# A change to a kernel

A Trainium2 kernel in raw Bass. Each change is traced through the code before it is run; then its result is given, and at the end why.

## The inputs

From the reference program:

~~~python
D_MODEL = 1024
BATCH = 1
SEQ = 512
DEPTH = 2
DEC_BATCH = 8
DEC_SEQ = 1
PAST_LEN = 256
PAGE_SIZE = 128
D_PLE = 256
N_AB_LAYERS = (DEPTH + 1) // 2
N_C_LAYERS = DEPTH // 2
H_A = 8
HD_A = 64
D_A = H_A * HD_A
D_B = D_MODEL - D_A
CONV_B = 3
D_RNN = D_MODEL
N_BLK_C = 8
BS_C = D_RNN // N_BLK_C
CONV_C = 4
LRU_C = 8.0
D_FF = 2816
Q_BLOCK = 128
N_NORMS = 7
EPS = 1e-6
NEG = -1e30
D_IN_AB = 3 * D_A + H_A + 3 * D_B
AB_SPLITS = (D_A, 2 * D_A, 3 * D_A, 3 * D_A + H_A, 3 * D_A + H_A + D_B, 3 * D_A + H_A + 2 * D_B)
kernel_name = 'fox_conv_rglru_hybrid_step'
~~~

The reference program's inputs, by name, type and shape:

~~~text
x_prompt: float32 [1, 512, 1024]
x_sample: float32 [8, 1, 1024]
p_prompt: float32 [2, 1, 512, 256]
p_sample: float32 [2, 8, 1, 256]
cache_k: float32 [20, 1, 128, 8, 64]
cache_v: float32 [20, 1, 128, 8, 64]
cache_logf: float32 [20, 1, 128, 8]
state_conv_b: float32 [8, 1, 2, 512]
state_conv_c: float32 [8, 1, 3, 1024]
state_h_c: float32 [8, 1, 1024]
page_table: int32 [8, 2]
norms: float32 [2, 7, 1024]
ffn1_wi: float32 [2, 1024, 5632]
ffn1_wo: float32 [2, 2816, 1024]
ffn2_wi: float32 [2, 1024, 5632]
ffn2_wo: float32 [2, 2816, 1024]
ple_w_pe: float32 [2, 256, 1024]
ple_w_pg: float32 [2, 1024, 1024]
ab_w_in: float32 [1, 1024, 3080]
ab_b_f: float32 [1, 8]
ab_conv_w: float32 [1, 3, 512]
ab_w_out: float32 [1, 1024, 1024]
c_w_in: float32 [1, 1024, 2048]
c_conv_w: float32 [1, 4, 1024]
c_conv_b: float32 [1, 1024]
c_w_rg: float32 [1, 8, 128, 128]
c_b_rg: float32 [1, 1024]
c_w_ig: float32 [1, 8, 128, 128]
c_b_ig: float32 [1, 1024]
c_lam: float32 [1, 1024]
c_w_out: float32 [1, 1024, 1024]
~~~

## The kernel

This version passes the check below. Parts that the changes do not touch are left out, as marked.

~~~python
import math
from contextlib import ExitStack
import numpy as np
import concourse.bass as bass
from concourse import mybir
F32 = mybir.dt.float32
F32R = mybir.dt.float32r
I32 = mybir.dt.int32
ALU = mybir.AluOpType
ACT = mybir.ActivationFunctionType
AXX = mybir.AxisListType.X
P = 128
D = 1024
KC = D // P
SEQ, DEC = 512, 8
TOK = SEQ + DEC
HALF = TOK // 2
DEPTH = 2
D_FF = 2816
FT = D_FF // P
HID = (14, FT - 14)
HEADS, HD = 8, 64
AC = HEADS * HD // P
D_A = HEADS * HD
CB, CC = 3, 4
LRU_C = 8.0
PLE_K = 256 // P
PAGES, PAGE = 2, 128
PAST = PAGES * PAGE
BH = DEC * HEADS
NN = 7
EPS = 1e-6
NEG = -1e30
QB = SEQ // P
ACCS = 4
UNIT = 2048
RING = 4
STEPS = DEC * PAGES // RING
PARAMS = {}
# ... lines 40 to 45 left out
N_PARAMS = _at
IDENT, MASK, SAME_B, TO_BH, TO_ROWS = 0, P, 2 * P, 2 * P + DEC, 2 * P + DEC + BH
N_CONST = TO_ROWS + AC * P
def decode_step(h):
    return ["dec_s2", "dec_s3", "dec_t", "dec_p", "dec_o0", "dec_o1", "dec_o2", "dec_o3"][h]
B_TILES = {4: [0, 1], 5: [2], 6: [3]}
MIX_HEAD = 7
class Plan:
    def __init__(self):
        self.job, self.units, self.unit, self.last_of, self.size = {}, [], {}, {}, 0
    def add_job(self, name, unit=None):
        self.job[name] = len(self.job)
        if unit is not None:
            self.last_of[unit] = name
    def add_unit(self, name, what):
        size = what[3] * sum(b - a for a, b in what[4])
        self.unit[name] = len(self.units)
        self.units.append((name, self.size, size, what))
        self.size += P * size
    def refills(self):
        return {job: self.unit[u] + 2 for u, job in self.last_of.items() if self.unit[u] + 2 < len(self.units)}
def col(i, n=1):
    return (i * P, (i + n) * P)
# ... lines 69 to 84 left out
    def out_tiles(s, what, ks):
        for m in range(KC):
            pl.add_unit(f"{s}.part{m}", (*what, 0, ks, [col(m)]))
            pl.add_job(f"{s}.part{m}", f"{s}.part{m}")
# ... lines 89 to 99 left out
        for half, k0 in enumerate((0, HID[0])):
# ... lines 101 to 164 left out
        def pair(kind, m):
            pl.add_job(f"{s}.{kind}{m}", f"{s}.{kind}{m}")
            pl.add_job(f"{s}.{kind}{m + 1}", f"{s}.{kind}{m}")
        def gates(m):
            pl.add_unit(f"{s}.ri{m}", ("c_w_ri", 0, 0, 1, [col(2 * m, 4)]))
            for n in (m, m + 1):
                pl.add_job(f"{s}.r{n}", f"{s}.ri{m}")
                pl.add_job(f"{s}.i{n}", f"{s}.ri{m}")
        def gate(m):
            pl.add_unit(f"{s}.gt{m}", ("c_w_in", 0, 0, KC, [col(m, 2)]))
            pair("gt", m)
# ... lines 176 to 195 left out
PLAN = make_plan()
SUBS = 4 * DEPTH
POSTS = [s for s in range(SUBS) if s % 4]
IS_FFN = lambda s: s % 2 == 0
S_AB, S_C = 1, 5
def trunk(nc, weights, params_d, const_d, x_d, p_d, kpages_d, vpages_d, lfpages_d, table_d,
          y_o, k_o, v_o, logf_o, cx_o, cbstate_o, xr_o, ccstate_o, h_o):
    J, U = PLAN.job, PLAN.unit
    REFILL = PLAN.refills()
# ... lines 205 to 207 left out
    with ctx:
        def sb(name, shape, dt=F32):
            return ctx.enter_context(nc.sbuf_tensor(name, shape, dt))
        def sem(name):
            return ctx.enter_context(nc.semaphore(name))
        def overlay(*groups):
            made, most = [], 0
            for group in groups:
                with ExitStack() as own:
                    made += [own.enter_context(nc.sbuf_tensor(n, s, dt)) for n, s, dt in group]
                    most = max(most, sum(4 * math.prod(s[1:]) for _, s, _ in group))
            sb("under_" + groups[0][0][0], [P, (most + 63) // 4])
            return made
# ... lines 221 to 234 left out
        rs_post = sb("rs_post", [P, TOK])
        xsum = sb("xsum", [P, TOK])
        ysum = sb("ysum", [P, TOK])
        xsq = [sb(f"xsq{i}", [P, TOK]) for i in range(2)]
        ysq = [sb(f"ysq{i}", [P, TOK]) for i in range(2)]
        t = [sb(f"t{i}", [P, TOK]) for i in range(2)]
# ... lines 241 to 276 left out
        acc = [ctx.enter_context(nc.psum_tensor(f"acc{i}", [P, 2, 512], F32)) for i in range(ACCS)]
        def par(name, i=0, n=1, parts=P):
            at = PARAMS[name][0] + i
            return params[0:parts, at:at + n]
        def gain(s, which, c, scaled=False):
            src = half_norm if scaled else params
            at = ((s // 4) * NN + which) * KC + c
            return src[:, at:at + 1]
        def pre_gain(s, c):
            return gain(s, (0, 2, 4, 6)[s % 4], c)
        def post_gain(s, c):
            return gain(s, (None, 1, 3, 5)[s % 4], c, scaled=IS_FFN(s - 1))
        def mixed_of(c, early, late):
            return early[:, c, :] if c < 4 else late[:, c, :]
        def gate_buffers(c):
            return (ysq[1], xsq[0], xsq[1]) if c % 2 == 0 else (t[0], t[1], rs_post)
        def cols(ap, half):
            return ap[:, half * HALF:(half + 1) * HALF]
        def two(ap):
            return ap.rearrange("p (a n) -> p a n", a=2)
        def half_of(ap, half):
            return ap[:, :, half * HALF:(half + 1) * HALF]
        def both(ap, half):
            return cols(ap, half).unsqueeze(1).broadcast_to([P, 2, HALF])
        def acc_of(name):
            return acc[J[name] % ACCS]
        def tile_of(j):
            return acc[j % ACCS][:, :, 0:HALF]
# ... lines 305 to 320 left out
        ysq_ready, ysum_added = sem("ysq_ready"), sem("ysum_added")
        xsq_ready, xsum_added = sem("xsq_ready"), sem("xsum_added")
        t_ready, x_ready, ple_x = sem("t_ready"), sem("x_ready"), sem("ple_x")
        acth_ready, actl_ready = sem("acth_ready"), sem("actl_ready")
        silu_ready, h_ready = sem("silu_ready"), sem("h_ready")
        hidh_ready, hidl_ready = sem("hidh_ready"), sem("hidl_ready")
        ph_ready, pl_ready, sig_ready, pe_t = sem("ph_ready"), sem("pl_ready"), sem("sig_ready"), sem("pe_t")
        y_stored = sem("y_stored")
        stored = sem("stored")
        f_z, f_exp, f_log, f_ch = sem("f_z"), sem("f_exp"), sem("f_log"), sem("f_ch")
        ch_hi_ready, ch_lo_ready, ident_ready = sem("ch_hi_ready"), sem("ch_lo_ready"), sem("ident_ready")
        scores_ready, exp_ready, probs_ready = sem("scores_ready"), sem("exp_ready"), sem("probs_ready")
        cx_made, cx_ready, bcx_ready = sem("cx_made"), sem("cx_ready"), sem("bcx_ready")
        mixh_ready, mixl_ready = sem("mixh_ready"), sem("mixl_ready")
        qbd_zero, qbd_ready, kqbd_ready = sem("qbd_zero"), sem("qbd_ready"), sem("kqbd_ready")
        dscores_ready, dexp_ready, dprobs_ready = sem("dscores_ready"), sem("dexp_ready"), sem("dprobs_ready")
        xc_ready, xch_ready, xcl_ready = sem("xc_ready"), sem("xch_ready"), sem("xcl_ready")
        tail_ready = sem("tail_ready")
        tr_done, a_done, a2_ready, ti_ready = sem("tr_done"), sem("a_done"), sem("a2_ready"), sem("ti_ready")
        v_ready, xi_ready, root_ready, gelu_ready = sem("v_ready"), sem("xi_ready"), sem("root_ready"), sem("gelu_ready")
        u_ready = sem("u_ready")
        hs_ready, hg_ready = sem("hs_ready"), sem("hg_ready")
        dve_order, act_order = sem("dve_order"), sem("act_order")
        block = ctx.enter_context(nc.Block())
        def across(s):
            return REFILL[f"{s - 1}.out67.1"]
        ACROSS = [across(s) for s in POSTS]
        def wait_job(eng, name_or_j):
            j = J[name_or_j] if isinstance(name_or_j, str) else name_or_j
            eng.wait_ge(acc_ready, j + 1)
        def wait_drained(eng, name):
            eng.wait_ge(drained[J[name] % ACCS], J[name] // ACCS + 1)
        def drains(ins, name):
            ins.then_inc(drained[J[name] % ACCS], 1)
        stat_order = [f"{s}.{w}" for s in range(SUBS) for w in ("post0", "post1", "pre0", "pre1", "pre")
                      if f"{s}.{w}" in J]
        def rs_count(name):
            return stat_order.index(name) + 1
        def x_count(s, half, c):
            return 2 * KC * POSTS.index(s) + KC * half + c + 1
        def act_count(s, half, c):
            return sum(2 * KC if n % 4 else KC for n in range(s)) + KC * half + c + 1
        def added_count(s, half, c):
            return sum(2 * (KC - 1) if n % 4 else KC - 1 for n in range(s)) + (KC - 1) * half + c
        def ysum_count(s, n):
            return 9 * POSTS.index(s) + n
        def wait_first(eng, s, i):
            for half in range(2):
                wait_drained(eng, f"{s}.first{i // 2}.{half}")
        @block.sync
        def _(sp):
            sp.dma_start(params[:, :], params_d).then_inc(in_params, 16)
            for i in range(4):
                for n in range(2):
                    at, size = PLAN.units[n][1:3]
                    part = slice(i * size // 4, (i + 1) * size // 4)
                    sp.dma_start(raw[n][:, part], weights[at:at + P * size].rearrange("(p n) -> p n", p=P)[:, part])\
                        .then_inc(quarter_loaded[n][i], 16)
                    c = 2 * i + n
                    sp.dma_start(x[:, c, :], x_d[:, c, :]).then_inc(in_x[c], 16)
            def load(n, slot, size, src):
                sp.wait_ge(lo_ready, n - 1)
                sp.dma_start(raw[slot][:, 0:size], src.rearrange("(p n) -> p n", p=P)).then_inc(raw_loaded[slot], 16)
            n = 2
            while n < n_units:
                _, at, size, _ = PLAN.units[n]
                alike = 1
                while n + alike < n_units and PLAN.units[n + alike][2] == size:
                    alike += 1
                pairs = alike // 2
                if pairs >= 2:
                    with sp.Fori(0, pairs) as i:
                        for e in range(2):
                            load(n + e + 2 * i, (n + e) % 2, size,
                                 weights[bass.ds(at + e * P * size + i * (2 * P * size), P * size)])
                    n += 2 * pairs
                else:
                    load(n, n % 2, size, weights[at:at + P * size])
                    n += 1
            for m in range(KC):
                sp.wait_ge(ple_x, KC * (DEPTH - 1) + m + 1)
                sp.dma_start(y_o[:, m, :], x[:, m, :]).then_inc(y_stored, 16)
            sp.wait_ge(y_stored, 16 * KC)
        @block.gpsimd
        def _(pool):
            pool.memset(mean_of[:, :], 1.0 / D).then_inc(consts_made, 1)
            pool.memset(one[:, :], 1.0).then_inc(consts_made, 1)
            pool.memset(eps[:, :], EPS).then_inc(consts_made, 1)
            pool.dma_start(const[:, :], const_d).then_inc(in_const, 16)
            pool.dma_start(table[:, :], table_d).then_inc(in_table, 16)
            def add_squares(s):
                for c in range(1, KC):
                    pool.wait_ge(xsq_ready, act_count(s, 0, c))
                    if c > 1:
                        pool.wait_ge(xsum_added, added_count(s, 0, c - 1))
                    nc.gpsimd.tensor_tensor(xsum[:, :], xsum[:, :], xsq[c % 2][:, :], ALU.add)\
                        .then_inc(xsum_added, 1)
            def add_half(s, half, c):
                pool.wait_ge(xsq_ready, act_count(s, half, c))
                if c > 1:
                    pool.wait_ge(xsum_added, added_count(s, half, c - 1))
                nc.gpsimd.tensor_tensor(cols(xsum, half), cols(xsum, half), cols(xsq[c % 2], half), ALU.add)\
                    .then_inc(xsum_added, 1)
            def across_split(s, part):
                n = across(s)
                size = PLAN.units[n][2]
                if part:
                    pool.wait_ge(hi_ready, n + 1)
                else:
                    pool.wait_ge(across_hi, POSTS.index(s) + 1)
                at = slice(part * size // 2, (part + 1) * size // 2)
                nc.gpsimd.tensor_tensor(w_lo[n % 2][:, at], raw[n % 2][:, at], w_hi[n % 2][:, at].bitcast(F32),
                                        ALU.subtract).then_inc(lo_ready if part else across_lo, 1)
            def begin(s):
                add_half(s, 0, 1)
                across_split(s, 0)
                add_half(s, 0, 2)
                add_half(s, 0, 3)
                across_split(s, 1)
                for c in range(4, KC):
                    add_half(s, 0, c)
                for c in range(1, KC):
                    add_half(s, 1, c)
            def store(out, src):
                pool.dma_start(out, src).then_inc(stored, 16)
                count[0] += 16
            count = [0]
            for s in range(SUBS):
                if s in POSTS:
                    if s % 4 == 3:
                        wait_job(pool, f"{s - 1}.out67.1")
                        pool.dma_start(p_raw[:, :, :], p_d[s // 4]).then_inc(p_loaded, 16)
                    begin(s)
                else:
                    add_squares(s)
                if s % 4 == 3:
                    pool.wait_ge(ph_ready, s // 4 + 1)
                    nc.gpsimd.tensor_tensor(p_lo[:, :, :], p_raw[:, :, :], p_hi[:, :, :].bitcast(F32),
                                            ALU.subtract).then_inc(pl_ready, 1)
                    if s + 1 < SUBS:
                        for m in range(KC):
                            wait_drained(pool, f"{s}.pe{m}")
                            nc.gpsimd.tensor_tensor(x[:, m, :], x[:, m, :], sig[:, m, :], ALU.add).then_inc(ple_x, 1)
                if s == S_AB:
                    pool.wait_ge(x_ready, x_count(s, 1, KC - 1))
                    nc.gpsimd.memset(qbd[:, :, :, :], 0.0).then_inc(qbd_zero, 1)
                    pool.wait_ge(in_table, 16)
                    def gather(step):
                        src = kpages_d if step < STEPS else vpages_d
                        if step:
                            wait_job(pool, f"{s}.dec_{'so'[(step - 1) // STEPS]}{(step - 1) % STEPS}")
                        for i in range(RING):
                            n = step % STEPS * RING + i
                            page = pool.value_load(table[0:1, n:n + 1], min_val=0, max_val=kpages_d.shape[0] - 1)
                            pool.dma_start(ring[:, i, :], src[bass.ds(page, 1), :, :]
                                           .rearrange("a p n -> (a p) n")).then_inc(ring_loaded, 16)
                    gather(0)
                    for n in range(DEC * PAGES):
                        page = pool.value_load(table[0:1, n:n + 1], min_val=0, max_val=kpages_d.shape[0] - 1)
                        b, g = divmod(n, PAGES)
                        pool.dma_start(dlf[b * HEADS:(b + 1) * HEADS, g * PAGE:(g + 1) * PAGE],
                                       lfpages_d[bass.ds(page, 1), :, :].rearrange("a h n -> (a h) n"))\
                            .then_inc(lf_loaded, 16)
                    gather(1)
                    gather(2)
                    for h in range(HEADS):
                        if h < AC:
                            wait_drained(pool, f"{s}.c{h}")
                            wait_drained(pool, f"{s}.x{h}")
                            nc.gpsimd.tensor_tensor(t[0][:, :], t[0][:, :], t[1][:, :], ALU.mult).then_inc(cx_made, 1)
                        for m in B_TILES.get(h, []):
                            wait_drained(pool, f"{s}.b{m}")
                            nc.gpsimd.tensor_tensor(conv[:, m, :], conv[:, m, :], t[m % 2][:, :], ALU.mult)\
                                .then_inc(bcx_ready, 1)
                        if h in (0, 1, 4, 5, 6):
                            gather(3 + h if h < 2 else 1 + h)
                    wait_drained(pool, f"{s}.k3")
                    store(k_o, k[:, :, :])
                    wait_drained(pool, f"{s}.v3")
                    store(v_o, v[:, :, :])
                    pool.wait_ge(f_log, 1)
                    store(logf_o, logf[:, :])
                    pool.wait_ge(cx_ready, AC)
                    store(cx_o, cx_tail[:, :, :])
                    state = par("state_b", 0, AC * (CB - 1) * DEC).rearrange("p (c j b) -> p c j b", c=AC, j=CB - 1)
                    store(cbstate_o, state[:, :, CB - 2, :])
                    pool.wait_ge(stored, count[0])
                if s == S_C:
                    for c in range(KC):
                        pool.wait_ge(xch_ready, c + 1)
                        nc.gpsimd.tensor_tensor(xc_lo[:, c % 4, :], xi[:, c, :], xc_hi[:, c % 4, :].bitcast(F32),
                                                ALU.subtract).then_inc(xcl_ready, 1)
                    pool.wait_ge(tail_ready, KC)
                    store(xr_o, xr_tail[:, :, :])
                    state = par("state_c", 0, KC * (CC - 1) * DEC)\
                        .rearrange("p (c j) -> p c j", c=KC)
                    store(ccstate_o, state[:, :, DEC:(CC - 1) * DEC])
                    for c in range(KC):
                        pool.wait_ge(root_ready, c + 1)
                        pool.wait_ge(xi_ready, c + 1)
                        nc.gpsimd.tensor_tensor(lru_v[:, c, :], lru_v[:, c, :], xi[:, c, :], ALU.mult)\
                            .then_inc(u_ready, 1)
                    pool.wait_ge(hs_ready, 2 * KC)
                    store(h_o, xi[:, :, SEQ - 1:TOK])
                    pool.wait_ge(stored, count[0])
        @block.scalar
        def _(act):
            order = [0]
            def chained(ins):
                order[0] += 1
                ins.then_inc(act_order, 1)
                act.wait_ge(act_order, order[0])
            def split_hi(n, slot, size, before=None):
                act.wait_ge(raw_loaded[slot], 16 * (n // 2) + 16 if isinstance(n, int) else n)
                if before is not None:
                    act.wait_ge(acc_ready, before + 1)
                nc.scalar.activation(w_hi[slot][:, 0:size], raw[slot][:, 0:size], ACT.Copy).then_inc(hi_ready, 1)
            def refill(n):
                split_hi(n, n % 2, PLAN.units[n][2], last_job[n - 2] if n >= 2 else None)
            def done(name):
                if name in REFILL and REFILL[name] not in ACROSS:
                    refill(REFILL[name])
            def split_quarter(n, i):
                part = slice(i * UNIT // 4, (i + 1) * UNIT // 4)
                act.wait_ge(quarter_loaded[n][i], 16)
                nc.scalar.activation(w_hi[n][:, part], raw[n][:, part], ACT.Copy)\
                    .then_inc(quarter_hi if i < 3 else hi_ready, 1)
            act.wait_ge(consts_made, 3)
# ... lines 549 to 551 left out
            def statistics(name, rs):
                wait_job(act, name)
                drains(nc.scalar.activation(two(rs[:, :]), tile_of(J[name]), ACT.Sqrt, bias=eps[:, 0:1]), name)
            def high(s, c):
# ... lines 556 to 563 left out
                if c >= 3:
                    act.wait_ge(xsum_added, added_count(s, 0, c - 2))
                nc.scalar.activation(xsum[:, :] if c == 0 else xsq[c % 2][:, :], x[:, c, :], ACT.Square)\
                    .then_inc(xsq_ready, 1)
            def begin_whole(s):
                for c in range(1 if s else 0, KC):
# ... lines 570 to 575 left out
            def root(name, rs, half):
                wait_job(act, name)
                drains(nc.scalar.activation(cols(rs, half), acc_of(name)[:, 0, 0:HALF], ACT.Sqrt, bias=eps[:, 0:1]), name)
            def high_half(s, half, c):
                act.wait_ge(x_ready, x_count(s, half, c))
                nc.scalar.activation(cols(act_hi[:, c, :], half), cols(x[:, c, :], half), ACT.Copy,
                                     scale=pre_gain(s, c)).then_inc(acth_ready, 1)
            def square_half(s, half, c):
                if c >= 3:
                    act.wait_ge(xsum_added, added_count(s, half, c - 2))
                nc.scalar.activation(cols(xsum if c == 0 else xsq[c % 2], half), cols(x[:, c, :], half), ACT.Square)\
                    .then_inc(xsq_ready, 1)
            def across_half(s, part):
                n = across(s)
# ... lines 590 to 596 left out
                nc.scalar.activation(w_hi[n % 2][:, at], raw[n % 2][:, at], ACT.Copy)\
                    .then_inc(hi_ready if part else across_hi, 1)
            def begin(s):
                root(f"{s}.post0", rs_post, 0)
                done(f"{s - 1}.out45.1")
                square_pair(s - 1, "out45.1")
                for c in (0, 1):
                    high_half(s, 0, c)
                    square_half(s, 0, c)
                across_half(s, 0)
                for c in (2, 3):
                    high_half(s, 0, c)
                    square_half(s, 0, c)
                across_half(s, 1)
                high_half(s, 0, 4)
                square_pair(s - 1, "out67.1")
                for c in (5, 6, 7):
                    high_half(s, 0, c)
                for c in (4, 5, 6, 7):
                    square_half(s, 0, c)
                root(f"{s}.post1", rs_post, 1)
                for c in range(KC):
                    high_half(s, 1, c)
                    square_half(s, 1, c)
                    if c == 4:
                        root(f"{s}.pre0", rs_pre, 0)
                done(f"{s}.first0.1")
                root(f"{s}.pre1", rs_pre, 1)
                done(f"{s}.first1.1")
                if s % 4 == 3:
                    act.wait_ge(p_loaded, 16 * (s // 4 + 1))
                    nc.scalar.activation(p_hi[:, :, :], p_raw[:, :, :], ACT.Copy).then_inc(ph_ready, 1)
# ... lines 629 to 674 left out
                    def straight(i):
                        for e in range(2):
                            j = k0 + 2 * i + e
                            if j == 0 and s % 4 == 0:
                                done(f"{s}.u0")
                            hidden(s, j - k0, (J[f"{s}.g{j}"] if f"{s}.g{j}" in J else None, tile0 + j), e,
                                   lambda: done(f"{s}.u{j}") if j and f"{s}.u{j}" in J else None)
# ... lines 682 to 700 left out
            def hidden_refill(n, last, i):
                slot = n % 2
                act.wait_ge(raw_loaded[slot], 16 * i + 16 * ((n + 2) // 2 + 1))
                act.wait_ge(acc_ready, ACCS * i + (last + 1))
                nc.scalar.activation(w_hi[slot][:, :], raw[slot][:, :], ACT.Copy).then_inc(hi_ready, 1)
            def attention(s):
                act.wait_ge(f_z, 1)
                chained(nc.scalar.activation(xsq[0][0:HEADS, :], t[0][0:HEADS, :], ACT.Abs))
                nc.scalar.activation(xsq[1][0:HEADS, :], xsq[0][0:HEADS, :], ACT.Exp, scale=-1.0).then_inc(f_exp, 1)
                done(f"{s}.f")
                act.wait_ge(in_const, 16)
# ... lines 712 to 723 left out
                def decay_row(h):
                    name = f"{s}.ck{h}"
                    wait_job(act, name)
                    if h:
                        wait_drained(act, f"{s}.s{h - 1}.2")
                    drains(nc.scalar.activation(ckb[:, :], acc_of(name)[:, 0, :], ACT.Copy), name)
                def exponentials(h):
                    for qb in range(QB):
                        w = (qb + 1) * P
                        act.wait_ge(scores_ready, QB * h + qb + 1)
                        nc.scalar.activation(sc[:, qb, 0:w], sc[:, qb, 0:w], ACT.Exp, bias=nmx[:, qb:qb + 1],
                                             accum_out=den[:, qb:qb + 1]).then_inc(exp_ready, 1)
# ... lines 736 to 773 left out
                def conv_hi(c):
                    if c >= 4:
                        wait_job(act, f"{s}.i{c - 4}")
                    act.wait_ge(xc_ready, c + 1)
                    nc.scalar.activation(xc_hi[:, c % 4, :], xi[:, c, :], ACT.Copy).then_inc(xch_ready, 1)
                    nc.scalar.activation(xr_tail[:, c, :], lru_v[:, c, SEQ - CC + 1:TOK], ACT.Copy)\
                        .then_inc(tail_ready, 1)
# ... lines 781 to 818 left out
                def gelu(c):
                    wait_drained(act, f"{s}.gt{c}")
                    nc.scalar.activation(gt[:, c, :], gt[:, c, :], ACT.Gelu_apprx_tanh).then_inc(gelu_ready, 1)
                def mixed_hi(c):
                    act.wait_ge(hg_ready, c + 1)
                    nc.scalar.activation(mixed_of(c, xc_hi, act_hi), t[c % 2][:, :], ACT.Copy).then_inc(mixh_ready, 1)
# ... lines 825 to 838 left out
                    else:
                        wait_drained(act, f"{s}.gate{m}")
                    nc.scalar.activation(sig[:, m, :], sig[:, m, :], ACT.Sigmoid).then_inc(sig_ready, 1)
                    done(f"{s}.gate{m}")
                    if m == KC - 1 and s + 1 < SUBS:
                        wait_job(act, f"{s}.gate{m}")
                        high(s + 1, 0)
                    if m % 4 == 3:
                        done(f"{s}.pe{m}")
            for s in range(SUBS):
                (begin if s % 4 else begin_whole)(s)
                {S_AB: attention, S_C: recurrent}.get(s, ffn if IS_FFN(s) else ple)(s)
        @block.vector
        def _(dve):
            order = [0]
            def chained(ins):
                order[0] += 1
                ins.then_inc(dve_order, 1)
                dve.wait_ge(dve_order, order[0])
            def split_lo(slot, size, n):
                dve.wait_ge(hi_ready, n + 1)
                nc.vector.tensor_tensor(w_lo[slot][:, 0:size], raw[slot][:, 0:size],
                                        w_hi[slot][:, 0:size].bitcast(F32), ALU.subtract).then_inc(lo_ready, 1)
            def refill(n):
                split_lo(n % 2, PLAN.units[n][2], n)
            def done(name):
                if name in REFILL and REFILL[name] not in ACROSS:
                    refill(REFILL[name])
            def log1p(e, parts, tmp, between=lambda: None):
                a, b = tmp
                chained(nc.vector.tensor_scalar(a, e, 2.0, None, ALU.add))
                chained(nc.vector.reciprocal(a, a))
                chained(nc.vector.tensor_tensor(e, e, a, ALU.mult))
                chained(nc.vector.tensor_tensor(a, e, e, ALU.mult))
                chained(nc.vector.tensor_scalar(b, a, 1.0 / 15, None, ALU.mult))
                for odd in (13, 11, 9, 7, 5, 3):
                    if odd == 7:
                        between()
                    chained(nc.vector.scalar_tensor_tensor(out=b, in0=b, scalar=1.0 / odd, in1=a,
                                                           op0=ALU.add, op1=ALU.mult))
                chained(nc.vector.scalar_tensor_tensor(out=e, in0=b, scalar=1.0, in1=e, op0=ALU.add, op1=ALU.mult))
            def split_quarter(n, i):
                part = slice(i * UNIT // 4, (i + 1) * UNIT // 4)
                if i < 3:
                    dve.wait_ge(quarter_hi, 2 * i + n + 1)
                else:
                    dve.wait_ge(hi_ready, n + 1)
                nc.vector.tensor_tensor(w_lo[n][:, part], raw[n][:, part], w_hi[n][:, part].bitcast(F32),
                                        ALU.subtract).then_inc(quarter_lo if i < 3 else lo_ready, 1)
            dve.wait_ge(in_params, 16)
            nc.vector.tensor_scalar(half_norm[:, :], par("norm", 0, DEPTH * NN * KC), 0.5, None, ALU.mult)\
                .then_inc(half_made, 1)
            dve.wait_ge(nl_act, 1)
            e = lru[:, KC:2 * KC]
            log1p(e, P, (lru[:, 2 * KC:3 * KC], lru[:, 3 * KC:4 * KC]))
            chained(nc.vector.tensor_scalar(lru[:, 0:KC], par("lam", 0, KC), -1.0, 0.0, ALU.mult, ALU.max))
            chained(nc.vector.scalar_tensor_tensor(out=lru[:, 0:KC], in0=e, scalar=2.0, in1=lru[:, 0:KC],
                                                   op0=ALU.mult, op1=ALU.add))
            chained(nc.vector.tensor_scalar(lru[:, KC:2 * KC], lru[:, 0:KC], LRU_C / 2, None, ALU.mult))
            chained(nc.vector.tensor_scalar(lru[:, 0:KC], lru[:, 0:KC], -LRU_C / 2, None, ALU.mult))
            chained(nc.vector.tensor_scalar(lru[:, 2 * KC:3 * KC], par("b_rg", 0, KC), 0.5, None, ALU.mult))
            nc.vector.tensor_scalar(lru[:, 3 * KC:4 * KC], par("b_ig", 0, KC), 0.5, None, ALU.mult)\
                .then_inc(nl_made, 1)
            def low(s, c):
                dve.wait_ge(acth_ready, act_count(s, 0, c))
                nc.vector.scalar_tensor_tensor(out=act_lo[:, c, :], in0=x[:, c, :], scalar=pre_gain(s, c),
                                               in1=act_hi[:, c, :].bitcast(F32), op0=ALU.mult,
                                               op1=ALU.subtract).then_inc(actl_ready, 1)
            def begin_whole(s):
                for c in range(1 if s else 0, KC):
                    if s == 0 and c % 2 == 0:
                        split_quarter(0, c // 2)
                    low(s, c)
                    if s == 0 and c % 2 == 0:
                        split_quarter(1, c // 2)
                wait_drained(dve, f"{s}.pre")
                nc.vector.reciprocal(rs_pre[:, :], rs_pre[:, :]).then_inc(rs_ready, 1)
                dve.wait_ge(rs_ready, rs_count(f"{s}.pre"))
            def invert(name, rs, half):
                wait_drained(dve, name)
                nc.vector.reciprocal(cols(rs, half), cols(rs, half)).then_inc(rs_ready, 1)
                dve.wait_ge(rs_ready, rs_count(name))
            def scale_half(s, half, c):
                nc.vector.scalar_tensor_tensor(out=cols(t[c % 2], half), in0=cols(y[:, c, :], half),
                                               scalar=post_gain(s, c), in1=cols(rs_post, half), op0=ALU.mult,
                                               op1=ALU.mult).then_inc(t_ready, 1)
            def join_half(s, half, c):
                dve.wait_ge(t_ready, x_count(s, half, c))
                nc.vector.tensor_tensor(cols(x[:, c, :], half), cols(x[:, c, :], half), cols(t[c % 2], half), ALU.add)\
                    .then_inc(x_ready, 1)
            def low_half(s, half, c):
                dve.wait_ge(acth_ready, act_count(s, half, c))
                nc.vector.scalar_tensor_tensor(out=cols(act_lo[:, c, :], half), in0=cols(x[:, c, :], half),
                                               scalar=pre_gain(s, c), in1=cols(act_hi[:, c, :], half).bitcast(F32),
                                               op0=ALU.mult, op1=ALU.subtract).then_inc(actl_ready, 1)
            def first_drain(s, u, half):
                name = f"{s}.first{u}.{half}"
                wait_job(dve, name)
                src, rs = tile_of(J[name]), both(rs_pre, half)
                if IS_FFN(s):
                    ins = nc.vector.tensor_tensor(half_of(gu[u], half), src, rs, ALU.mult)
                elif s == S_AB:
                    ins = nc.vector.scalar_tensor_tensor(out=half_of(q[:, 2 * u:2 * u + 2, :], half), in0=src,
                                                         scalar=HD ** -0.5, in1=rs, op0=ALU.mult, op1=ALU.mult)
                else:
                    out = lru_v if s == S_C else sig
                    ins = nc.vector.tensor_tensor(half_of(out[:, 2 * u:2 * u + 2, :], half), src, rs, ALU.mult)
                drains(ins, name)
            def begin(s):
                invert(f"{s}.post0", rs_post, 0)
                dve.wait_ge(half_made, 1)
                out_pair(s - 1, "out45.1")
                scale_half(s, 0, 0)
                scale_half(s, 0, 1)
                join_half(s, 0, 0)
                join_half(s, 0, 1)
                done(f"{s - 1}.out45.1")
                low_half(s, 0, 0)
                add_pair(s - 1, "out45.1")
                for c in range(2, KC):
                    scale_half(s, 0, c)
                    low_half(s, 0, c - 1)
                    join_half(s, 0, c)
                    if c == 4:
                        out_pair(s - 1, "out67.1")
                    if c == 6:
                        add_pair(s - 1, "out67.1")
                low_half(s, 0, KC - 1)
                invert(f"{s}.post1", rs_post, 1)
                scale_half(s, 1, 0)
                for c in range(KC):
                    join_half(s, 1, c)
                    if c < KC - 1:
                        scale_half(s, 1, c + 1)
                    low_half(s, 1, c)
                    if c == 4:
                        invert(f"{s}.pre0", rs_pre, 0)
                        first_drain(s, 0, 0)
                    if c == 6:
                        first_drain(s, 1, 0)
                invert(f"{s}.pre1", rs_pre, 1)
                first_drain(s, 0, 1)
                done(f"{s}.first0.1")
                first_drain(s, 1, 1)
                done(f"{s}.first1.1")
            def scaled(out, name):
                wait_job(dve, name)
                drains(nc.vector.tensor_tensor(two(out), tile_of(J[name]), two(rs_pre[:, :]), ALU.mult), name)
            def hidden(s, j, e, gate, up, tile, unit_lo):
                if gate is not None:
                    for out, (a, wait, _) in ((gs[e], gate), (us[e], up)):
                        dve.wait_ge(acc_ready, wait)
                        nc.vector.tensor_tensor(two(out), acc[a][:, :, 0:HALF], two(rs_pre[:, :]), ALU.mult)\
                            .then_inc(drained[a], 1)
                unit_lo()
                dve.wait_ge(silu_ready, tile + 1)
                if gate is not None:
                    dve.wait_ge(drained[up[0]], up[2])
                else:
                    wait_first(dve, s, 2 * e)
                nc.vector.tensor_tensor(us[e], us[e], gs[e], ALU.mult).then_inc(h_ready, 1)
                dve.wait_ge(h_ready, tile + 1)
                dve.wait_ge(hidh_ready, tile + 1)
                pick = (lambda z: z[:, j, :]) if isinstance(j, int) else \
                    (lambda z: z[:, j, :].rearrange("p a n -> p (a n)"))
                nc.vector.tensor_tensor(pick(hid_lo), us[e], pick(hid_hi).bitcast(F32), ALU.subtract)\
                    .then_inc(hidl_ready, 1)
            def out_pair(s, pair):
                name = f"{s}.{pair}"
                half, at = int(pair[-1]), 6 if pair.startswith("out67") else 4
                out = half_of(y[:, at:at + 2, :], half)
                wait_job(dve, name)
                drains(nc.vector.tensor_tensor(out, tile_of(J[name]), out, ALU.add) if IS_FFN(s) else
                       nc.vector.tensor_copy(out, tile_of(J[name])), name)
            def add_square(s, m):
                dve.wait_ge(ysq_ready, KC * POSTS.index(s + 1) + m + 1)
                if m > 1:
                    dve.wait_ge(ysum_added, ysum_count(s + 1, m - 1))
                nc.vector.tensor_tensor(ysum[:, :], ysum[:, :], ysq[m % 2][:, :], ALU.add).then_inc(ysum_added, 1)
            def add_pair(s, pair):
                half, e = int(pair[-1]), pair.startswith("out67")
                dve.wait_ge(ysq_ready, KC * POSTS.index(s + 1) + 5 + e + 2 * half)
                for i in range(1 if e else 2):
                    dve.wait_ge(ysum_added, ysum_count(s + 1, 3 + 2 * e + 3 * half + i))
                    nc.vector.tensor_tensor(cols(ysum, half), cols(ysum, half), cols(ysq[e], i), ALU.add)\
                        .then_inc(ysum_added, 1)
            def outputs(s):
                for m in range(4):
                    name = f"{s}.out{m}"
                    wait_job(dve, name)
                    out = two(y[:, m, :])
                    drains(nc.vector.tensor_tensor(out, tile_of(J[name]), out, ALU.add) if IS_FFN(s) else
                           nc.vector.tensor_copy(out, tile_of(J[name])), name)
                    if m:
                        add_square(s, m)
                    done(name)
                for pair in ("out45.0", "out67.0"):
                    out_pair(s, pair)
                    add_pair(s, pair)
            def ffn(s):
                tile0 = FT * (s // 2)
                k0 = 0
                for half in range(2):
                    pairs = HID[half] // 2
                    def straight(i):
                        for e in range(2):
                            j = k0 + 2 * i + e
                            if f"{s}.g{j}" not in J:
                                hidden(s, j - k0, e, None, None, tile0 + j, lambda: None)
                                continue
                            g, u = J[f"{s}.g{j}"], J[f"{s}.u{j}"]
                            if j == 0:
                                done(f"{s}.u0")
                            hidden(s, j - k0, e, (g % ACCS, g + 1, g // ACCS + 1), (u % ACCS, u + 1, u // ACCS + 1),
                                   tile0 + j, lambda: done(f"{s}.u{j}") if j else None)
                    first = 0
                    if half == 0:
                        straight(0)
                        first = 1
                    j0 = k0 + 2 * first
                    base = J[f"{s}.g{j0}"]
                    unit = U[f"{s}.in{j0}"]
                    with dve.Fori(0, pairs - 1 - first) as i:
                        for e in range(2):
                            g, u = base + 2 * e, base + 2 * e + 1
                            hidden(s, bass.ds(2 * i + (2 * first + e), 1), e,
                                   (g % ACCS, ACCS * i + (g + 1), None),
                                   (u % ACCS, ACCS * i + (u + 1), i + (u // ACCS + 1)),
                                   2 * i + (tile0 + j0 + e),
                                   lambda: split_lo((unit + e) % 2, UNIT, 2 * i + (unit + e + 2)))
                    straight(pairs - 1)
                    if half == 0:
                        for m in range(KC):
                            name = f"{s}.part{m}"
                            wait_job(dve, name)
                            drains(nc.vector.tensor_copy(two(y[:, m, :]), tile_of(J[name])), name)
# ... lines 1075 to 1077 left out
            def attention(s):
# ... lines 1079 to 1087 left out
                name = f"{s}.f"
                z, mag, e = t[0][0:HEADS, :], xsq[0][0:HEADS, :], xsq[1][0:HEADS, :]
                wait_job(dve, name)
                drains(nc.vector.tensor_tensor(two(z), acc_of(name)[0:HEADS, :, 0:HALF], two(rs_pre[0:HEADS, :]),
# ... lines 1092 to 1097 left out
                def first_keys():
                    for m in (0, 1):
                        scaled(k[:, m, :], f"{s}.k{m}")
                        done(f"{s}.k{m}")
# ... lines 1102 to 1297 left out
                def mixed_lo(c):
                    dve.wait_ge(hg_ready, c + 1)
                    dve.wait_ge(mixh_ready, KC + c + 1)
                    nc.vector.tensor_tensor(mixed_of(c, xc_lo, act_lo), t[c % 2][:, :],
                                            mixed_of(c, xc_hi, act_hi).bitcast(F32), ALU.subtract)\
                        .then_inc(mixl_ready, 1)
# ... lines 1304 to 1349 left out
            for s in range(SUBS):
                (begin if s % 4 else begin_whole)(s)
                {S_AB: attention, S_C: recurrent}.get(s, ffn if IS_FFN(s) else ple)(s)
        @block.tensor
        def _(pe):
            def claim(j, turn=None):
                if turn is not None:
                    pe.wait_ge(drained[j % ACCS], turn)
                elif j >= ACCS:
                    pe.wait_ge(drained[j % ACCS], j // ACCS)
                return acc[j % ACCS]
            def chunk(a, slot, at, hi, lo, first, last, width=P):
                for n, (w, m) in enumerate(((w_hi, hi), (w_hi, lo), (w_lo, hi))):
                    for half in range(2):
                        ins = nc.tensor.matmul(a[0:width, half, 0:HALF], w[slot][:, at:at + width],
                                               m[:, half * HALF:(half + 1) * HALF],
                                               start=first and n == 0, stop=last and n == 2)
                return ins
            def parts(hi, lo):
                return lambda c: (hi[:, c, :], lo[:, c, :])
            act_in = parts(act_hi, act_lo)
            def tile(j, slot, ks, at, inp, turn=None, wait=None, width=P):
                a = claim(j, turn)
                for c in range(ks):
                    if wait is not None:
                        wait(c)
                    ins = chunk(a, slot, at(c), *inp(c), c == 0, c == ks - 1, width)
                ins.then_inc(acc_ready, 1)
            def wait_unit(n):
                pe.wait_ge(lo_ready, n + 1)
            def pair(s, names, unit, ks=KC, tiles=2, inp=None):
                n = U[f"{s}.{unit}"]
                wait_unit(n)
                for i, name in enumerate(names):
                    tile(J[f"{s}.{name}"], n % 2, ks, lambda c: (c * tiles + i) * P, inp or act_in)
            def k_outer(jobs, units, inp, wait_hi, wait_lo, chunks=range(KC), before_last=lambda: None):
                accs = [claim(j) for j in jobs]
                def product(n, c, w, part, start, stop):
                    unit = units[n // 2]
                    at = (2 * c + n % 2) * P
                    for half in range(2):
                        ins = nc.tensor.matmul(accs[n][:, half, 0:HALF], w[unit % 2][:, at:at + P],
                                               part[:, half * HALF:(half + 1) * HALF], start=start, stop=stop)
                    return ins
                def wait_split(c, n, quarter, ready):
                    unit = units[n // 2]
                    if n % 2 == 0:
                        if unit < 2 and c % 2 == 0 and c < 6:
                            pe.wait_ge(quarter, c + n // 2 + 1)
                        elif c == (6 if unit < 2 else chunks[0]):
                            pe.wait_ge(ready, unit + 1)
# ... lines 1401 to 1417 left out
            def mean_half(name, parts):
                a = claim(J[name])
                for i, part in enumerate(parts):
                    ins = nc.tensor.matmul(a[:, 0, 0:HALF], mean_of[:, :], part, start=i == 0,
                                           stop=i == len(parts) - 1)
                ins.then_inc(acc_ready, 1)
            def post(s, half):
                pe.wait_ge(ysum_added, ysum_count(s, 9 if half else 6))
                pe.wait_ge(ysq_ready, KC * POSTS.index(s) + (8 if half else 6))
                mean_half(f"{s}.post{half}", [cols(ysum, half), cols(ysq[1], 1)])
            def pre_half(s, half):
                pe.wait_ge(xsum_added, added_count(s, half, KC - 1))
                mean_half(f"{s}.pre{half}", [cols(xsum, half)])
            def half_pair(name, unit, half, chunks, inp, wait_hi=None, wait_lo=None, before=None, after=None):
                accs = claim(J[name])
                for i, c in enumerate(chunks):
                    if before is not None:
                        before(i)
                    hi, lo = inp(c)
                    hi, lo = cols(hi, half), cols(lo, half)
                    for k, (w, part, wait) in enumerate(((w_hi, hi, wait_hi), (w_lo, hi, None), (w_hi, lo, wait_lo))):
                        if wait is not None:
# ... lines 1440 to 1447 left out
            def last_pairs(s, inp):
# ... lines 1449 to 1455 left out
                half_pair(f"{s}.out67.1", n + 1, 1, range(KC), inp,
                          after=lambda i, ins: ins.then_inc(slot_half_free, 1) if i == 3 else None)
            def begin(s, names, units):
                n = U[f"{s}.{units[0]}"]
                hi = lambda half: lambda c: pe.wait_ge(acth_ready, act_count(s, half, c))
                lo = lambda half: lambda c: pe.wait_ge(actl_ready, act_count(s, half, c))
                def across_ready(c):
                    if c == 0:
                        pe.wait_ge(across_hi, POSTS.index(s) + 1)
                        pe.wait_ge(across_lo, POSTS.index(s) + 1)
                    if c == 4:
                        wait_unit(n + 1)
                wait_unit(n)
                half_pair(f"{s}.first0.0", n, 0, range(KC), act_in, hi(0), lo(0),
                          before=lambda i: post(s, 1) if i == 6 else None)
                half_pair(f"{s}.first1.0", n + 1, 0, range(KC), act_in, before=across_ready)
                half_pair(f"{s}.first0.1", n, 1, range(KC), act_in, hi(1), lo(1),
                          before=lambda i: pre_half(s, 0) if i == 1 else None)
                half_pair(f"{s}.first1.1", n + 1, 1, range(KC), act_in,
                          before=lambda i: pre_half(s, 1) if i == 2 else None)
            def begin_whole(s, tiles, units):
                un = [U[f"{s}.{u}"] for u in units]
                def pre():
                    pe.wait_ge(xsum_added, added_count(s, 0, KC - 1))
                    a = claim(J[f"{s}.pre"])
                    for half in range(2):
                        ins = nc.tensor.matmul(a[:, half, 0:HALF], mean_of[:, :], cols(xsum, half),
                                               start=True, stop=True)
                    ins.then_inc(acc_ready, 1)
                k_outer([J[f"{s}.{n}"] for n in tiles[0:3]], un, act_in,
                        lambda c: pe.wait_ge(acth_ready, act_count(s, 0, c)),
                        lambda c: pe.wait_ge(actl_ready, act_count(s, 0, c)), before_last=pre)
                tile(J[f"{s}.{tiles[3]}"], un[1] % 2, KC, lambda c: (2 * c + 1) * P, act_in)
            def ffn(s):
                (begin if s % 4 else begin_whole)(s, ["g0", "u0", "g1", "u1"], ["in0", "in1"])
                tile0 = FT * (s // 2)
                k0 = 0
# ... lines 1493 to 1519 left out
            def mixer_out(s, n0, chunks=range(KC), inp=act_in):
                un = [U[f"{s}.out0"], U[f"{s}.out2"]]
                k_outer([J[f"{s}.out{m}"] for m in range(3)], un, inp,
                        lambda c: pe.wait_ge(mixh_ready, n0 + list(chunks).index(c) + 1),
                        lambda c: pe.wait_ge(mixl_ready, n0 + list(chunks).index(c) + 1), chunks)
                tile(J[f"{s}.out3"], un[1] % 2, KC, lambda c: (2 * c + 1) * P, inp)
                last_pairs(s, inp)
            def attention(s):
                begin(s, ["q0", "q1", "q2", "q3"], ["q0", "q2"])
                n = U[f"{s}.f"]
                wait_unit(n)
# ... lines 1531 to 1651 left out
            def recurrent(s):
                begin(s, ["xr0", "xr1", "xr2", "xr3"], ["xr0", "xr2"])
                def gates(m):
                    n = U[f"{s}.ri{m}"]
# ... lines 1656 to 1673 left out
            def ple(s):
                begin(s, ["gate0", "gate1", "gate2", "gate3"], ["gate0", "gate2"])
                for m in (0, 4):
                    if m:
# ... lines 1678 to 1684 left out
def tiles_at(s, h):
    if h < AC:
        return [f"{s}.c{h}", f"{s}.x{h}"]
    return [f"{s}.b{m}" for m in B_TILES.get(h, [])]
# ... lines 1689 to 1699 left out
def kernel(**inputs):
# ... lines 1701 to 1704 left out
    def feature_major(m):
        return m.T.reshape(m.shape[1] // P, P, m.shape[0]).transpose(1, 0, 2)
    def by_chunk(m):
        lead = m.shape[:-1]
        return np.moveaxis(m.reshape(*lead, m.shape[-1] // P, P), -1, 0)
# ... lines 1710 to 1731 left out
    const[0:HEADS, TO_BH:TO_BH + BH] = np.tile(np.eye(HEADS), (1, DEC))
    const[0:BH, TO_ROWS:TO_ROWS + AC * P] = np.tile(np.repeat(np.eye(HEADS), HD, axis=1), (DEC, 1))
# ... lines 1734 to 1747 left out
    for name, value in host.items():
        value = np.ascontiguousarray(value)
        arrays[f"in_{name}"] = value
        args.append(nc.dram_tensor(f"in_{name}", value.shape, mybir.dt.from_np(value.dtype), kind="ExternalInput").ap())
    for name, shape in outs.items():
        args.append(nc.dram_tensor(f"out_{name}", shape, F32, kind="ExternalOutput").ap())
# ... lines 1754 to 1756 left out
    def tokens_of(m):
        return m.transpose(2, 1, 0).reshape(m.shape[2], -1)
# ... lines 1759 to 1772 left out
~~~

## The check

Each version is built for the chip and then run in the instruction-level simulator with its race detector on. The run must end, and the outputs must be finite and agree with the reference within bounds. A version can fail by a data race, a semaphore race, a deadlock, NaN or inf, wrong values, a read of memory that it has not written, or a refusal by the build. The simulator fills memory that was never written with NaN and refuses most reads of bytes that still belong to an earlier tile.

## Change 1, to the kernel above

~~~diff
--- before.py
+++ after.py
@@ -415,12 +415,6 @@
                         pool.wait_ge(xsum_added, added_count(s, 0, c - 1))
                     nc.gpsimd.tensor_tensor(xsum[:, :], xsum[:, :], xsq[c % 2][:, :], ALU.add)\
                         .then_inc(xsum_added, 1)
-            def add_half(s, half, c):
-                pool.wait_ge(xsq_ready, act_count(s, half, c))
-                if c > 1:
-                    pool.wait_ge(xsum_added, added_count(s, half, c - 1))
-                nc.gpsimd.tensor_tensor(cols(xsum, half), cols(xsum, half), cols(xsq[c % 2], half), ALU.add)\
-                    .then_inc(xsum_added, 1)
             def across_split(s, part):
                 n = across(s)
                 size = PLAN.units[n][2]
@@ -431,16 +425,6 @@
                 at = slice(part * size // 2, (part + 1) * size // 2)
                 nc.gpsimd.tensor_tensor(w_lo[n % 2][:, at], raw[n % 2][:, at], w_hi[n % 2][:, at].bitcast(F32),
                                         ALU.subtract).then_inc(lo_ready if part else across_lo, 1)
-            def begin(s):
-                add_half(s, 0, 1)
-                across_split(s, 0)
-                add_half(s, 0, 2)
-                add_half(s, 0, 3)
-                across_split(s, 1)
-                for c in range(4, KC):
-                    add_half(s, 0, c)
-                for c in range(1, KC):
-                    add_half(s, 1, c)
             def store(out, src):
                 pool.dma_start(out, src).then_inc(stored, 16)
                 count[0] += 16
@@ -450,7 +434,8 @@
                     if s % 4 == 3:
                         wait_job(pool, f"{s - 1}.out67.1")
                         pool.dma_start(p_raw[:, :, :], p_d[s // 4]).then_inc(p_loaded, 16)
-                    begin(s)
+                    across_split(s, 0)
+                    across_split(s, 1)
                 else:
                     add_squares(s)
                 if s % 4 == 3:
@@ -931,6 +916,12 @@
                 nc.vector.scalar_tensor_tensor(out=cols(act_lo[:, c, :], half), in0=cols(x[:, c, :], half),
                                                scalar=pre_gain(s, c), in1=cols(act_hi[:, c, :], half).bitcast(F32),
                                                op0=ALU.mult, op1=ALU.subtract).then_inc(actl_ready, 1)
+            def add_half(s, half, c):
+                dve.wait_ge(xsq_ready, act_count(s, half, c))
+                if c > 1:
+                    dve.wait_ge(xsum_added, added_count(s, half, c - 1))
+                nc.vector.tensor_tensor(cols(xsum, half), cols(xsum, half), cols(xsq[c % 2], half), ALU.add)\
+                    .then_inc(xsum_added, 1)
             def first_drain(s, u, half):
                 name = f"{s}.first{u}.{half}"
                 wait_job(dve, name)
@@ -959,11 +950,14 @@
                     scale_half(s, 0, c)
                     low_half(s, 0, c - 1)
                     join_half(s, 0, c)
+                    if c > 2:
+                        add_half(s, 0, c - 2)
                     if c == 4:
                         out_pair(s - 1, "out67.1")
                     if c == 6:
                         add_pair(s - 1, "out67.1")
                 low_half(s, 0, KC - 1)
+                add_half(s, 0, KC - 2)
                 invert(f"{s}.post1", rs_post, 1)
                 scale_half(s, 1, 0)
                 for c in range(KC):
@@ -971,11 +965,16 @@
                     if c < KC - 1:
                         scale_half(s, 1, c + 1)
                     low_half(s, 1, c)
+                    if c == 0:
+                        add_half(s, 0, KC - 1)
+                    if c > 1:
+                        add_half(s, 1, c - 1)
                     if c == 4:
                         invert(f"{s}.pre0", rs_pre, 0)
                         first_drain(s, 0, 0)
                     if c == 6:
                         first_drain(s, 1, 0)
+                add_half(s, 1, KC - 1)
                 invert(f"{s}.pre1", rs_pre, 1)
                 first_drain(s, 0, 1)
                 done(f"{s}.first0.1")
~~~

### Trace

**Step 1. The hunks, in order.**
1. Pool's `add_half` is removed. It touched `xsum`, `xsq[0..1]`, `xsq_ready` (waited) and `xsum_added` (waited and incremented).
2. Pool's `begin` is removed. It interleaved 14 half adds with the two `across_split` calls.
3. Pool's main loop now calls `across_split(s, 0)` and `across_split(s, 1)` back to back for `s in POSTS`.
4. Vector gains `add_half`, with the same operands and semaphores.
5. Vector's `begin`, first half: `add_half(s, 0, c - 2)` for c = 3..7, after `join_half(s, 0, c)`. After the loop comes `add_half(s, 0, KC - 2)`, behind `low_half(s, 0, KC - 1)`.
6. Vector's `begin`, second half: `add_half(s, 0, 7)` at c = 0, `add_half(s, 1, c - 1)` for c = 2..7, then `add_half(s, 1, 7)` before `invert(pre1)`.

**Step 2. Legality and coverage of the moved adds.** The operands are fp32 SBUF halves starting at partition 0. Both tensor inputs therefore start in the same quadrant, and the Trainium skill's hang rule for two SBUF inputs in different quadrants is not met. Half 0 gets c = 1..5 in the loop, 6 after it, and 7 in the second loop, which is seven adds. Half 1 gets c = 1..6 in the loop and 7 after it, also seven. The increments per sub-block remain 14, which is what `2 * (KC - 1)` in `added_count` assumes. The operands and counts hold.

**Step 3. Who increments `xsum_added` now.** Pool does so in `add_squares` for s = 0 and s = 4, and Vector does so for the posts. Could a wait be met by the wrong engine's increment at s = 1? The seven adds of s = 0 are followed by the Tensor wait `added_count(s, 0, KC - 1)` = 7, then by the `0.pre` tile. ACT drains that tile and Vector waits with `wait_drained(dve, f"{s}.pre")`. Vector reaches s = 1 only after this, so Pool's seven increments precede Vector's first. The handover is closed for s = 1.

**Step 4. Waits lost with Pool's `begin`.** Pool no longer waits on `xsq_ready` in the posts. `across_split(s, 0)` keeps `across_hi`, and part 1 keeps `hi_ready, n + 1`. Each is the wait for the `w_hi` half that it reads, so the operand `w_hi[n % 2][:, at]` is covered. ACT's `across_half` is partly left out. Its printed tail increments `across_hi` for part 0 and `hi_ready` for part 1, which feeds those waits.

**Step 5. First half at s = 1: numbers.** `POSTS.index(1)` = 0.
- `x_count(1, 0, c)` = c + 1.
- `act_count(1, 0, c)` = 8 + c + 1, with the 8 coming from s = 0.
- `added_count(1, 0, c)` = 7 + c.

ACT's order in `begin`: root post0; `done` for `out45.1`, a refill; a pair of squares for `out45.1`; high 0, square 0, high 1, square 1; `across_half` 0; high 2, square 2, high 3, square 3; `across_half` 1; high 4; `square_pair` for `out67.1`; high 5, 6, 7; only then squares 4, 5, 6, 7.

**Step 6. Vector trips c = 2 to 5.**
- c = 2: scale 2, `low_half(1)` (high 1 is issued early), join 2; `c > 2` is false.
- c = 3: scale 3, low 2, join 3 (`x_ready` 4), then `add_half(1, 0, 1)`, which waits `xsq_ready >= 10`. Square 1 provides it. `xsum_added` goes to 8.
- c = 4: low 3 needs high 3, which stands ahead of square 3 on ACT. Square 3 waits `added_count(1, 0, 1)` = 8, met on the previous trip. Join 4 gives `x_ready` 5. `add_half(1, 0, 2)` waits `xsq_ready >= 11`, met by square 2. Then `out_pair(s - 1, "out67.1")` drains that tile.
- c = 5: low 4 needs high 4, which needs `x_ready >= 5`, already met. Join 5 gives 6. `add_half(1, 0, 3)` waits `xsq_ready >= 12`, from square 3. `xsum_added` goes to 10.

No circular wait appears among the printed lines of these trips.

**Step 7. Vector trip c = 6.** Scale 6 comes first. Low 5 needs `high_half(1, 0, 5)`, which needs `x_ready >= 6`, so it can run. Join 6 raises `x_ready` to 7. Next is the new `if c > 2: add_half(s, 0, c - 2)`, that is `add_half(1, 0, 4)`, with `dve.wait_ge(xsq_ready, act_count(1, 0, 4))` = 13.

Where does the thirteenth `xsq_ready` come from? s = 0 gave eight and squares 0..3 of s = 1 gave four, so the count stands at 12. The thirteenth is `square_half(1, 0, 4)`.

On ACT that square stands behind `for c in (5, 6, 7): high_half(s, 0, c)`. `high_half(1, 0, 7)` begins with `act.wait_ge(x_ready, x_count(1, 0, 7))` = 8. `x_ready` is 7, and the eighth increment is `join_half(1, 0, 7)`, which Vector issues on trip c = 7, behind the add it is waiting in.

**Step 8. Can anything else break that ring?** The printed increment of `x_ready` is the one in Vector's `join_half`; Pool's trunk updates go to `ple_x`. `xsq_ready` is incremented by `high`'s square and by `square_half`. `square_pair` is left out, but its result is consumed through `ysq_ready` in `add_pair`. An extra `xsq_ready` from it would also shift every `act_count` wait away from its square. The Trainium skill describes each engine's own instruction stream with its own program counter, and ACT and DVE queues as strict FIFO. Square 4 therefore cannot pass the stalled high 7 on ACT, and join 7 cannot pass the stalled add 4 on Vector. The ring is: Vector's add 4 → ACT's square 4 → ACT's high 7 → Vector's join 7 → Vector's add 4. In the removed version the add sat on Pool, so Vector went on to join 7 while Pool waited.

**Step 9. Remaining places, briefly.** In the second half, `add_half(s, 0, 7)` follows `join_half(1, 0)` and needs square 7 of half 0, which ACT issues before root post1. `add_half(s, 1, c - 1)` trails by one, and ACT's half 1 squares come right after each high. On ACT, square c of half 1 waits for add c − 2, and Vector's order supplies that with a join already ahead. No second ring shows there, though the first half is never left.

**Step 10. Weighing.** The lag of two chunks in the first loop fits ACT's order for c up to 3 but not for chunk 4, whose square is held until all eight joins are done. The stall depends only on program order and exact counts (13 against 12, 8 against 7), so every schedule meets it in the first post sub-block, s = 1. No race or wrong value was found ahead of it. The forecast is a deadlock between the Vector and Scalar engines, with Tensor, Pool and the weight loads stalling behind them.

Verdict before the run: it deadlocks (chance of passing: 3 in 100).

### Result

The version deadlocked.

~~~text
DeadlockException: Deadlock detected!
simulate(): machine quiescent with 18 timeline(s) still parked — deadlock:
  core 0 I-1583: parked on SemWait { wait: SyncWait { sync_type: semaphore, id: 145, ant_name: Some("x_ready"), wait_mode: sem_ge_imm, wait_value: Some(8), wait_reg: None }, receive_overhead_ns: 8 }
  core 0 I-16813: parked on SemWait { wait: SyncWait { sync_type: semaphore, id: 125, ant_name: Some("lo_ready"), wait_mode: sem_ge_reg, wait_value: None, wait_reg: Some("SP_tmp_169") }, receive_overhead_ns: 0 }
  core 0 I-3689: parked on SemWait { wait: SyncWait { sync_type: semaphore, id: 142, ant_name: Some("xsq_ready"), wait_mode: sem_ge_imm, wait_value: Some(13), wait_reg: None }, receive_overhead_ns: 11 }
[cut]
~~~

## Trying a fix

Step 7 found this fault. I-1583, waiting `x_ready` >= 8, fits ACT's `high_half(1, 0, 7)`; I-3689, waiting `xsq_ready` >= 13, fits Vector's `add_half(1, 0, 4)`. The list is cut. Adds 4 and later must follow `join_half(s, 0, 7)`, yet add 5 must precede `invert(post1)`.

~~~diff
--- before.py
+++ after.py
@@ -951,5 +951,5 @@
                     low_half(s, 0, c - 1)
                     join_half(s, 0, c)
-                    if c > 2:
+                    if 2 < c < 6:
                         add_half(s, 0, c - 2)
                     if c == 4:
@@ -958,5 +958,6 @@
                         add_pair(s - 1, "out67.1")
                 low_half(s, 0, KC - 1)
-                add_half(s, 0, KC - 2)
+                for c in range(4, KC - 1):
+                    add_half(s, 0, c)
                 invert(f"{s}.post1", rs_post, 1)
                 scale_half(s, 1, 0)
~~~

The loop keeps adds 1 to 3, whose squares precede ACT's run of highs 5 to 7. Adds 4 to 6 now follow join 7, so high 7 can finish. Squares 6 and 7 need adds 4 and 5, which stand ahead of `invert(post1)`. Half 0 still has seven adds in count order. The second half shows no ring. The remaining risk is a wait in left-out lines or an ordering that Pool's old adds supplied. Chance of passing: 90 in 100.

The patched version passed the check.

The patched version passed, so in the simulator the ring is gone and no second fault shows behind it. It was not run on a chip. The patch cures the fault by moving add 4 behind join 7. Adds 5 and 6 already stood behind join 7 in change 1; they follow add 4 in the new loop, and add 5 now also stands behind `low_half(s, 0, KC - 1)`. All fourteen adds of a post sub-block stay on Vector. Neither hunk was tested alone. The printed second half shows no other place to mend.

## Why change 1 failed

The code's own waits decide the case: an engine must not wait for an increment that stands, in another engine's queue, behind a wait that only an instruction issued later by the first engine can meet. The Trainium skill has separate instruction streams per engine and strict FIFO for ACT and DVE. Before the change Pool held these adds, so Vector went on to join 7. A chip would also hang by that rule (not run).

The trace in hindsight. The forecast was right, and steps 6 and 7 decided it.

Step 8 leaned on the left-out `square_pair`, arguing that an extra `xsq_ready` increment there would shift every `act_count` wait. The stall itself settles that no such increment frees the add. Step 4 rested on the partly left-out `across_half`. ACT's stall at high 7 stands behind both of its calls at s = 1, and the patched version keeps Pool's two back-to-back `across_split` calls. Step 9's second half is not exercised by the failing run; the patched version keeps those lines and meets no deadlock there in the simulator.

To carry over. When work that waits on a semaphore moves onto an engine that also produces for the signaller, list the signaller's queue in order. Check that nothing ahead of the awaited increment needs an instruction which the receiving engine issues after the moved wait.
